# Vector-engine schedule and scratch halves for the bonus and gate factors of the second RWKV token tile

A Trainium2 kernel in raw Bass, reviewed for correctness before it was run.

## The reference

~~~python
import jax
import jax.numpy as jnp
from jax import lax
import numpy as np
D_MODEL = 1024
BATCH = 1
SEQ = 256
DEPTH = 2
CHUNK = 64
NORM_EPS = 1e-6
ROPE_BASE = 10000.0
RET_HEADS = 4
RET_DK = 128
RET_DV = 128
RET_QK_W = RET_HEADS * RET_DK
RET_W = RET_HEADS * RET_DV
RET_GN_EPS = 1e-5
RWKV_HEAD = 64
RWKV_HEADS = 8
RWKV_W = RWKV_HEADS * RWKV_HEAD
RWKV_DECAY_LORA = 64
RWKV_AAA_LORA = 64
RWKV_GATE_LORA = 160
RWKV_GN_EPS = 64e-5
RWKV_SPLITS = (RWKV_W, 2 * RWKV_W, 3 * RWKV_W, 3 * RWKV_W + RWKV_DECAY_LORA, 3 * RWKV_W + RWKV_DECAY_LORA + RWKV_AAA_LORA)
RWKV_COLS = 3 * RWKV_W + RWKV_DECAY_LORA + RWKV_AAA_LORA + RWKV_GATE_LORA
MLA_HEADS = 8
MLA_Q_LORA = 256
MLA_KV_LORA = 128
MLA_NOPE = 64
MLA_ROPE = 32
MLA_V = 64
MLA_W = MLA_HEADS * MLA_V
Q_BLOCK = 128
N_BRANCH = 3
BRANCH_W = 512
IN_SIZES = (RET_QK_W, RET_QK_W, RET_W, RET_W, RWKV_COLS, MLA_Q_LORA, MLA_KV_LORA + MLA_ROPE, N_BRANCH * D_MODEL)
IN_SPLITS = tuple(np.cumsum(IN_SIZES)[:-1].tolist())
IN_COLS = sum(IN_SIZES)
D_FF = 2816
N_EXPERTS = 8
TOP_K = 2
D_FF_EXPERT = 3584
N_DENSE = (DEPTH + 1) // 2
N_MOE = DEPTH // 2
kernel_name = "hybrid_retention_rwkv7_mla_moe_encoder"
def rms_norm(x, g):
    xf = x.astype(jnp.float32)
    y = xf * lax.rsqrt(jnp.mean(xf * xf, axis=-1, keepdims=True) + NORM_EPS)
    return (y * g.astype(jnp.float32)).astype(x.dtype)
def group_norm(x, eps):
    xc = x - jnp.mean(x, axis=-1, keepdims=True)
    return xc * lax.rsqrt(jnp.mean(xc * xc, axis=-1, keepdims=True) + eps)
def rope_tables(positions, dim):
    inv_freq = 1.0 / (ROPE_BASE ** (jnp.arange(0, dim, 2, dtype=jnp.float32) / dim))
    ang = positions.astype(jnp.float32)[..., None] * inv_freq
    return jnp.cos(ang), jnp.sin(ang)
def apply_rope(x, cos, sin):
    x1, x2 = jnp.split(x, 2, axis=-1)
    c = cos[:, :, None, :]
    s = sin[:, :, None, :]
    return jnp.concatenate([x1 * c - x2 * s, x1 * s + x2 * c], axis=-1).astype(x.dtype)
def token_shift(p):
    return jnp.pad(p, ((0, 0), (1, 0), (0, 0)))[:, :-1]
def retention_mix(q, k, v, g, cos, sin):
    f32 = jnp.float32
    B, S, _ = q.shape
    N, H = S // CHUNK, RET_HEADS
    q = apply_rope(q.reshape(B, S, H, RET_DK), cos, sin).astype(f32)
    k = apply_rope(k.reshape(B, S, H, RET_DK), cos, sin).astype(f32) * (RET_DK ** -0.5)
    v = v.reshape(B, S, H, RET_DV).astype(f32)
    log_gamma = jnp.log(1.0 - 2.0 ** (-5.0 - jnp.arange(H, dtype=f32)))
    idx = jnp.arange(CHUNK, dtype=f32)
    intra = jnp.exp(log_gamma[:, None, None] * jnp.abs(idx[:, None] - idx[None, :]))
    q_decay = jnp.exp(log_gamma[None, :] * (idx[:, None] + 1.0))
    k_decay = jnp.exp(log_gamma[None, :] * (CHUNK - 1.0 - idx[:, None]))
    chunk_decay = jnp.exp(log_gamma * CHUNK)
    qc = q.reshape(B, N, CHUNK, H, RET_DK)
    kc = k.reshape(B, N, CHUNK, H, RET_DK)
    vc = v.reshape(B, N, CHUNK, H, RET_DV)
    scores = jnp.einsum('bnihd,bnjhd->bnhij', qc, kc) * intra
    o = jnp.einsum('bnhij,bnjhe->bnihe', scores, vc)
    kv = jnp.einsum('bnjhd,bnjhe->bnhde', kc * k_decay[:, :, None], vc)
    def step(state, kv_n):
        return state * chunk_decay[None, :, None, None] + kv_n, state
    _, prev = lax.scan(step, jnp.zeros((B, H, RET_DK, RET_DV), f32), jnp.moveaxis(kv, 1, 0))
    prev = jnp.moveaxis(prev, 0, 1)
    o = o + jnp.einsum('bnihd,bnhde->bnihe', qc, prev) * q_decay[:, :, None]
    o = group_norm(o.reshape(B, S, H, RET_DV), RET_GN_EPS).reshape(B, S, RET_W)
    return o * jax.nn.silu(g.astype(f32))
def rwkv7_mix(p, mu, w0, w2, a0, a2, g2, k_k, k_a, r_k, lnx_w):
    f32 = jnp.float32
    B, S, _ = p.shape
    p = p.astype(f32)
    xs = p + (token_shift(p) - p) * mu.astype(f32)
    r, k, v, xw, xa, xg = jnp.split(xs, RWKV_SPLITS, axis=-1)
    w_log = -jax.nn.softplus(-(w0.astype(f32) + jnp.tanh(xw) @ w2.astype(f32))) - 0.5
    decay = jnp.exp(-jnp.exp(w_log))
    a = jax.nn.sigmoid(a0.astype(f32) + xa @ a2.astype(f32))
    g = jax.nn.sigmoid(xg) @ g2.astype(f32)
    shp = (B, S, RWKV_HEADS, RWKV_HEAD)
    kk = (k * k_k.astype(f32)).reshape(shp)
    kk = kk * lax.rsqrt(jnp.sum(kk * kk, axis=-1, keepdims=True) + 1e-12)
    k = k * (1.0 + (a - 1.0) * k_a.astype(f32))
    r, k, v, decay, a = (t.reshape(shp) for t in (r, k, v, decay, a))
    b = kk * a
    def step(state, inp):
        r_t, w_t, k_t, v_t, kk_t, b_t = inp
        sa = -jnp.einsum('bhvk,bhk->bhv', state, kk_t)
        state = state * w_t[:, :, None, :] + sa[..., None] * b_t[:, :, None, :] + v_t[..., None] * k_t[:, :, None, :]
        return state, jnp.einsum('bhvk,bhk->bhv', state, r_t)
    seq = tuple(jnp.moveaxis(t, 1, 0) for t in (r, decay, k, v, kk, b))
    _, y = lax.scan(step, jnp.zeros((B, RWKV_HEADS, RWKV_HEAD, RWKV_HEAD), f32), seq)
    y = jnp.moveaxis(y, 0, 1)
    y = group_norm(y, RWKV_GN_EPS) * lnx_w.astype(f32).reshape(RWKV_HEADS, RWKV_HEAD)
    y = y + jnp.sum(r * k * r_k.astype(f32), axis=-1, keepdims=True) * v
    return y.reshape(B, S, RWKV_W) * g
def mla_mix(qa, kva, q_norm, w_qb, kv_norm, w_kvb, cos, sin):
    B, S, _ = qa.shape
    q = (rms_norm(qa, q_norm) @ w_qb).reshape(B, S, MLA_HEADS, MLA_NOPE + MLA_ROPE)
    q_nope = q[..., :MLA_NOPE]
    q_pe = apply_rope(q[..., MLA_NOPE:], cos, sin)
    c_kv, k_pe = kva[..., :MLA_KV_LORA], kva[..., MLA_KV_LORA:]
    kv = (rms_norm(c_kv, kv_norm) @ w_kvb).reshape(B, S, MLA_HEADS, MLA_NOPE + MLA_V)
    k_nope, v = kv[..., :MLA_NOPE], kv[..., MLA_NOPE:]
    k_pe = apply_rope(k_pe[:, :, None, :], cos, sin)[:, :, 0, :]
    scale = (MLA_NOPE + MLA_ROPE) ** -0.5
    outs = []
    for i in range(S // Q_BLOCK):
        q0, k_end = i * Q_BLOCK, (i + 1) * Q_BLOCK
        s = (jnp.einsum('bqhd,bkhd->bhqk', q_nope[:, q0:k_end], k_nope[:, :k_end])
             + jnp.einsum('bqhr,bkr->bhqk', q_pe[:, q0:k_end], k_pe[:, :k_end])).astype(jnp.float32) * scale
        q_chunk = (q0 + np.arange(Q_BLOCK)) // CHUNK
        k_chunk = np.arange(k_end) // CHUNK
        s = jnp.where(k_chunk[None, :] <= q_chunk[:, None], s, -1e30)
        pr = jax.nn.softmax(s, axis=-1).astype(v.dtype)
        outs.append(jnp.einsum('bhqk,bkhe->bqhe', pr, v[:, :k_end]))
    return jnp.concatenate(outs, axis=1).reshape(B, S, MLA_W)
def swiglu(h, wg, wu, wd):
    return (jax.nn.silu(h @ wg) * (h @ wu)) @ wd
def moe_swiglu(h, router, wg, wu, wd):
    logits = (h @ router).astype(jnp.float32)
    top_v, top_i = lax.top_k(logits, TOP_K)
    top_w = jax.nn.softmax(top_v, axis=-1)
    comb = jnp.sum(jax.nn.one_hot(top_i, N_EXPERTS, dtype=jnp.float32) * top_w[..., None], axis=-2)
    out = jnp.zeros(h.shape, jnp.float32)
    for e in range(N_EXPERTS):
        out = out + comb[..., e:e + 1] * swiglu(h, wg[e], wu[e], wd[e]).astype(jnp.float32)
    return out.astype(h.dtype)
def setup_inputs(seed: int = 0) -> dict:
    key = jax.random.key(seed)
    ks = iter(jax.random.split(key, 40))
    f32 = jnp.float32
    def nrm(shape, scale):
        return jax.random.normal(next(ks), shape, f32) * scale
    def gain(shape):
        return 1.0 + nrm(shape, 0.05)
    L = DEPTH
    x = nrm((BATCH, SEQ, D_MODEL), 1.0)
    start = jax.random.randint(next(ks), (BATCH, 1), 0, 4096, dtype=jnp.int32)
    positions = start + jnp.arange(SEQ, dtype=jnp.int32)[None, :]
    rwkv_w0 = jnp.linspace(-6.5, -1.5, RWKV_W, dtype=f32)[None, :] + nrm((L, RWKV_W), 0.1)
    return {
        'x': x,
        'positions': positions,
        'attn_norm': gain((L, D_MODEL)),
        'w_in': nrm((L, D_MODEL, IN_COLS), D_MODEL ** -0.5),
        'rwkv_mu': jax.random.uniform(next(ks), (L, RWKV_COLS), f32),
        'rwkv_w0': rwkv_w0,
        'rwkv_w2': nrm((L, RWKV_DECAY_LORA, RWKV_W), 0.1),
        'rwkv_a0': nrm((L, RWKV_W), 0.1),
        'rwkv_a2': nrm((L, RWKV_AAA_LORA, RWKV_W), RWKV_AAA_LORA ** -0.5),
        'rwkv_g2': nrm((L, RWKV_GATE_LORA, RWKV_W), RWKV_GATE_LORA ** -0.5),
        'rwkv_k_k': 0.85 + nrm((L, RWKV_W), 0.05),
        'rwkv_k_a': gain((L, RWKV_W)),
        'rwkv_r_k': nrm((L, RWKV_HEADS, RWKV_HEAD), 0.1),
        'rwkv_lnx_w': gain((L, RWKV_W)),
        'mla_q_norm': gain((L, MLA_Q_LORA)),
        'mla_w_qb': nrm((L, MLA_Q_LORA, MLA_HEADS * (MLA_NOPE + MLA_ROPE)), MLA_Q_LORA ** -0.5),
        'mla_kv_norm': gain((L, MLA_KV_LORA)),
        'mla_w_kvb': nrm((L, MLA_KV_LORA, MLA_HEADS * (MLA_NOPE + MLA_V)), MLA_KV_LORA ** -0.5),
        'w_branch': nrm((L, N_BRANCH, BRANCH_W, D_MODEL), BRANCH_W ** -0.5),
        'w_o': nrm((L, D_MODEL, D_MODEL), D_MODEL ** -0.5),
        'ffn_norm': gain((L, D_MODEL)),
        'ffn_w_gate': nrm((N_DENSE, D_MODEL, D_FF), D_MODEL ** -0.5),
        'ffn_w_up': nrm((N_DENSE, D_MODEL, D_FF), D_MODEL ** -0.5),
        'ffn_w_down': nrm((N_DENSE, D_FF, D_MODEL), D_FF ** -0.5),
        'moe_router': nrm((N_MOE, D_MODEL, N_EXPERTS), D_MODEL ** -0.5),
        'moe_w_gate': nrm((N_MOE, N_EXPERTS, D_MODEL, D_FF_EXPERT), D_MODEL ** -0.5),
        'moe_w_up': nrm((N_MOE, N_EXPERTS, D_MODEL, D_FF_EXPERT), D_MODEL ** -0.5),
        'moe_w_down': nrm((N_MOE, N_EXPERTS, D_FF_EXPERT, D_MODEL), D_FF_EXPERT ** -0.5),
        'final_norm': gain((D_MODEL,)),
    }
def reference(x, positions, attn_norm, w_in, rwkv_mu, rwkv_w0, rwkv_w2, rwkv_a0, rwkv_a2, rwkv_g2,
              rwkv_k_k, rwkv_k_a, rwkv_r_k, rwkv_lnx_w, mla_q_norm, mla_w_qb, mla_kv_norm, mla_w_kvb,
              w_branch, w_o, ffn_norm, ffn_w_gate, ffn_w_up, ffn_w_down, moe_router, moe_w_gate,
              moe_w_up, moe_w_down, final_norm):
    B, S, _ = x.shape
    dt = x.dtype
    cos_ret, sin_ret = rope_tables(positions, RET_DK)
    cos_mla, sin_mla = rope_tables(positions, MLA_ROPE)
    h = x
    for l in range(DEPTH):
        hn = rms_norm(h, attn_norm[l])
        p = hn @ w_in[l]
        rq, rk, rv, rg, pw, qa, kva, gl = jnp.split(p, IN_SPLITS, axis=-1)
        y_ret = retention_mix(rq, rk, rv, rg, cos_ret, sin_ret)
        y_rwkv = rwkv7_mix(pw, rwkv_mu[l], rwkv_w0[l], rwkv_w2[l], rwkv_a0[l], rwkv_a2[l], rwkv_g2[l],
                           rwkv_k_k[l], rwkv_k_a[l], rwkv_r_k[l], rwkv_lnx_w[l])
        y_mla = mla_mix(qa, kva, mla_q_norm[l], mla_w_qb[l], mla_kv_norm[l], mla_w_kvb[l], cos_mla, sin_mla)
        ys = jnp.stack([y_ret.astype(dt), y_rwkv.astype(dt), y_mla.astype(dt)], axis=2)
        branch = jnp.einsum('bsnc,ncd->bsnd', ys, w_branch[l])
        gates = jax.nn.sigmoid(gl.reshape(B, S, N_BRANCH, D_MODEL))
        merged = jnp.sum(gates * branch, axis=2)
        h = h + (merged @ w_o[l]).astype(dt)
        hn = rms_norm(h, ffn_norm[l])
        if l % 2 == 0:
            f = swiglu(hn, ffn_w_gate[l // 2], ffn_w_up[l // 2], ffn_w_down[l // 2])
        else:
            f = moe_swiglu(hn, moe_router[l // 2], moe_w_gate[l // 2], moe_w_up[l // 2], moe_w_down[l // 2])
        h = h + f.astype(dt)
    return rms_norm(h, final_norm)
_drawn_inputs = setup_inputs
def setup_inputs(seed=0):
    import zlib
    import numpy as np
    out = dict(_drawn_inputs(seed))
    spreads = {}
    factors = {}
    for name, (base, spread) in spreads.items():
        noise = np.random.default_rng([zlib.crc32(name.encode()), seed]).standard_normal(out[name].shape)
        drawn = base * np.exp(spread * noise) if base else spread * noise
        out[name] = jnp.asarray(drawn.astype(out[name].dtype))
    for name, factor in factors.items():
        out[name] = (out[name] * factor).astype(out[name].dtype)
    return out
~~~

## The kernel before

This version passed the check below.

Parts that the change does not touch are left out, as marked.

~~~python
import numpy as np
import concourse.bass as bass
from concourse import mybir
F32 = mybir.dt.float32
I32 = mybir.dt.int32
ALU = mybir.AluOpType
ACT = mybir.ActivationFunctionType
AX = mybir.AxisListType
P = 128
SEQ, D, DEPTH, CHUNK = 256, 1024, 2, 64
T = SEQ // P
KD = D // P
RH, RW = 4, 512
NH, HD, W = 8, 64, 512
LORA = 288
RWCOLS = 3 * W + LORA
NOPE, ROPE, QK = 64, 32, 96
MLAC = 256 + 160
DFF, NE, FE = 2816, 8, 3584
DECAY = float(np.exp(-0.5))
EPS = 1e-6
RING = 3
BANKS = 8
SLOT = 4096
F32R = mybir.dt.float32r
HALF = SLOT // 2
PARTS = 3
QUARTER = SLOT // 4
QUARTERS = 24
G_PLACE = [0, 1, 2, 4] + [0, 1, 2, 3] * 3 + [0, 1, 2, 0] + [2, 0] * 2
DIAG = 16
C_RET, C_RWKV, C_MLA, C_GATE = 0, 2048, 2048 + RWCOLS, 2048 + RWCOLS + MLAC
def constants():
# ... lines 34 to 62 left out
    c["slots"] = np.tile(np.arange(P, dtype=np.float64), (P, 1))
    f32 = np.float32
    inv = [f32(1.0) / (f32(10000.0) ** (np.arange(0, d, 2, dtype=f32) / f32(d))) for d in (128, ROPE)]
    c["inv_freq"] = np.tile(np.concatenate(inv), (P, 1))
    c["experts"] = np.tile(np.arange(NE, dtype=np.float64), (P, 1))
    c["earlier"] = np.tile((np.arange(NE)[None, :] < np.arange(NE)[:, None]).reshape(1, -1), (P, 1))
# ... lines 69 to 74 left out
CONST_AT, CONST = constants()
LEVELS = int(np.log2(CHUNK // DIAG))
VECTORS = ["mu", "w0", "a0", "k_k", "k_a", "r_k", "lnx"]
VEC_AT = {"mu": (0, RWCOLS)}
for _n, _v in enumerate(VECTORS[1:]):
    VEC_AT[_v] = (RWCOLS + _n * W, W)
VEC_COLS = RWCOLS + 6 * W
GAIN_COLS = DEPTH * (2 * KD + 3)
TWO_PI = [6.28125]
# ... lines 84 to 86 left out
ROUND = 1.5 * 2 ** 23
BRANCHES = (0, 2, 1)
# ... lines 89 to 101 left out
IN_PANELS = [(C_RWKV + 1536, LORA), (C_RWKV, 512), (C_RWKV + 512, 512), (C_RWKV + 1024, 512),
             (0, 512), (512, 512), (1024, 512), (1536, 512), (C_MLA, MLAC)]
FFN_COLS = [512] * 5 + [256]
PAIRED = [4 * e + hp for hp in range(4) for e in range(2)]
def layer_jobs(l):
    A, V = "act", "vec"
# ... lines 108 to 156 left out
def moe_jobs():
    A, V = "act", "vec"
# ... lines 159 to 165 left out
JOBS = layer_jobs(0) + layer_jobs(1)
JOB_AT = {n: i for i, (n, _) in enumerate(JOBS)}
# ... lines 168 to 179 left out
BANK_OF, BEFORE = place_jobs()
PAIR = moe_jobs()
PAIR_AT = {n: i for i, (n, _) in enumerate(PAIR)}
# ... lines 183 to 193 left out
PAIR_BANK, PAIR_BEFORE = place_pair()
PANELS = panels()
AHEAD = 4
PAIRS = NE // 2
EP = 21
HALVES = 14 + 13
SURE = NE
SLOTS = 7
# ... lines 202 to 220 left out
class Signals:
    def __init__(self, nc):
# ... lines 223 to 301 left out
        self.state_ready = new("state_ready")
        self.rwkv_done = new("rwkv_done")
        self.y_pairs_done = new("y_pairs_done")
        self.route_exp = new("route_exp")
# ... lines 306 to 318 left out
def build(nc, x, positions, all_gains, w_in, rwkv_mu, rwkv_w0, rwkv_w2, rwkv_a0, rwkv_a2, rwkv_g2, rwkv_k_k,
# ... lines 320 to 354 left out
    E = at[0] + -(at[0] + VEC_COLS * 4) % even
# ... lines 356 to 360 left out
    prev = sb("prev", [P, T, RWCOLS])
    kk = sb("kk", [P, T, W], where=scratch)
    tmp = sb("tmp", [P, T, W], where=scratch + 4096)
    ab = sb("ab", [P, T, W], where=scratch + 8192)
    ld = sb("ld", [P, T, W])
    ec_at = at[0]
    ec = sb("ec", [P, T, W])
    enc = sb("enc", [P, T, W])
    gg = sb("gg", [P, T, W])
    y_rwkv = sb("y_rwkv", [P, T, W], where=hn_at)
    qa = sb("qa", [P, T, MLAC])
    B = at[0]
# ... lines 373 to 402 left out
    nw = sb("nw", [P, 4, P], where=B + 47104)
    st = sb("st", [P, 3, 4, HD], where=B + 49152)
    merged = sb("merged", [P, T, D], where=B)
    sigs = [sb(f"sig{n}", [P, 2, T, 512], where=w) for n, w in enumerate((E, E + 8192, ec_at))]
# ... lines 407 to 427 left out
    X = E
# ... lines 429 to 448 left out
    ey_rows = nc.dram_tensor("ey_rows", [(SURE + 4) * P, D], F32, kind="Internal").ap()
# ... lines 450 to 468 left out
    banks = [nc.alloc_psum_tensor(f"bank{i}", [P, 512], F32) for i in range(BANKS)]
    s = Signals(nc)
    x_loaded = [nc.alloc_semaphore(f"x{t}_loaded") for t in range(T)]
    half_loaded = [nc.alloc_semaphore(f"half{i}_loaded") for i in range(SLOTS)]
    slot_loaded = [nc.alloc_semaphore(f"slot{i}_loaded") for i in range(RING)]
    shift_loaded = [nc.alloc_semaphore(f"shift{j}_loaded") for j in range(4)]
    freed = {"act": s.freed_act, "vec": s.freed_vec}
    FR = {e: freed_count(len(JOBS) - 1, e) for e in freed}
    NP = len(PAIR)
    PF = {e: pair_freed(NP - 1, e) for e in freed}
    ITEM_FR = PF["act"] // 2
    LOOP_FR = {"act": FR["act"], "vec": FR["vec"] + AHEAD}
    NPAN = len(PANELS)
# ... lines 482 to 495 left out
    FIRST_FFN = next(m for m, p in enumerate(PANELS) if p[0] == "ffn_gate")
# ... lines 497 to 499 left out
    NIN = 2 * len(IN_PANELS)
# ... lines 501 to 538 left out
    SC_BANK = [banks[PAIR_BANK[f"gx{n}"]] for n in range(4)]
# ... lines 540 to 649 left out
    def _(pool):
# ... lines 651 to 655 left out
        G = nc.gpsimd
# ... lines 657 to 737 left out
    def _(act):
        own = Own(act, "act", s.act_step, s.freed_act)
        A = nc.scalar
# ... lines 741 to 756 left out
        for l in range(DEPTH):
# ... lines 758 to 839 left out
            own.step(A.activation(stat[:, 2, 0:4], stat[:, 2, 0:4], ACT.Sqrt), s.knroot_ready)
            copy_out(f"g0.{l}", gg[:, 0, :])
            own.step(A.activation(gx_hi[:], hnT[:], ACT.Copy), s.gx_hi_ready)
            copy_out(f"g1.{l}", gg[:, 1, :])
            for t in range(T):
                for q in range(2):
# ... lines 846 to 918 left out
            def turned_tile(t):
# ... lines 920 to 923 left out
                else:
                    own.step(A.activation(yT1_hi[:, :, tok], turned, ACT.Copy))
                    own.free(A.activation(tmp[:, 1, :], b[:], ACT.Copy), f"yT1{t}.{l}")
            def merged_out(t):
                for u in range(2):
# ... lines 929 to 942 left out
            for t in range(T):
# ... lines 944 to 978 left out
                for e in range(2):
                    copy_out(f"Y{t}{e}.{l}", y_rwkv[:, t, :].rearrange("p (a b d) -> p a b d", a=4, b=2)[:, :, e, :],
                             256)
            gate(10)
# ... lines 983 to 1116 left out
    def _(pe):
        M, TR = nc.tensor.matmul, nc.tensor.transpose
# ... lines 1119 to 1169 left out
        for l in range(DEPTH):
# ... lines 1171 to 1294 left out
            read_out(pe, f"mT13.{l}")
            scan_in = ((kk, 0), (pr, 0), (ab, 0), (pr, 512))
            def turn_mixer_inputs(t):
                for hp in range(4):
# ... lines 1299 to 1361 left out
            for t in range(T):
# ... lines 1363 to 1439 left out
                for c, ch in enumerate(chunks):
                    for hp in range(4):
                        for e in range(2):
                            ins = M(bs[c][64 * e:64 * e + 64, CHUNK * hp:CHUNK * hp + CHUNK],
                                    kk[ch, t, (2 * hp + e) * 64:(2 * hp + e) * 64 + 64], xt[ch, 4 * e + hp, :],
                                    start=True, stop=True)
                    done(ins)
# ... lines 1447 to 1468 left out
                if t:
                    pe.wait_ge(s.rwkv_done, T * l + 1)
                    transpose_tile(f"yT10.{l}", y_rwkv, 0, 0, 4)
                    correction(2)
                else:
# ... lines 1474 to 1554 left out
            last_branch(1, 0)
            pe.wait_ge(s.rwkv_done, T * (l + 1))
            transpose_tile(f"yT11.{l}", y_rwkv, 1, 0, 4)
            gate_units(93, 94)
            gate_units(95, 96)
# ... lines 1560 to 1761 left out
    def _(dve):
        own = Own(dve, "vec", s.vec_step, s.freed_vec)
        V = nc.vector
# ... lines 1765 to 1777 left out
        def add_to_h(job, t, u):
            b = product(dve, job)
            hs = h[:, t, 512 * u:512 * u + 512]
            free(tt(hs, b[:], hs, ALU.add), job)
        def group_variance(y, squares, c0, width, eps):
            mean, var = stat[:, 3, c0:c0 + 8], stat[:, 4, c0:c0 + 8]
            v = y.rearrange("p t (g e) -> p (t g) e", e=width)
# ... lines 1785 to 1812 left out
        for l in range(DEPTH):
# ... lines 1814 to 1866 left out
                                                op1=ALU.add))
                    settle()
                half_pi, pi = float(np.float32(np.pi / 2)), 3.1415925
                turn = rope_tmp[:, 0:160].rearrange("p (t n) -> p t n", t=T)
                step(V.tensor_scalar(turn, sinT[:], half_pi, -2 * np.pi, ALU.is_gt, ALU.mult))
                settle()
                step(V.scalar_tensor_tensor(out=cosT[:], in0=sinT[:], scalar=half_pi, in1=turn, op0=ALU.add, op1=ALU.add))
                settle()
                step(V.tensor_scalar(cosT[:], cosT[:], -pi, pi, ALU.max, ALU.min))
                step(V.tensor_scalar(sinT[:], sinT[:], -pi, pi, ALU.max, ALU.min), s.angles_ready)
            for j, (a, b_) in enumerate(((1536, RWCOLS), (0, 512), (512, 1024), (1024, 1536))):
                p_, old = pr[:, :, a:b_], prev[:, :, a:b_]
                in_lo(5 + 3 * j)
                dve.wait_ge(shift_loaded[j], 48 * (l + 1))
                step(tt(old, old, p_, ALU.subtract))
                in_lo(6 + 3 * j)
                settle()
                dve.wait_ge(s.mu_loaded, 16 * (l + 1))
                step(tt(old, old, each(VEC("mu", a, b_)), ALU.mult))
                in_lo(7 + 3 * j)
                settle()
                step(tt(p_, p_, old, ALU.add), None if j else s.xs_ready)
            settle()
            r, k, v = (pr[:, :, 512 * i:512 * i + 512] for i in range(3))
            dve.wait_ge(s.vec_loaded, 16 * 6 * (l + 1))
            step(tt(kk[:], k, each(VEC("k_k")), ALU.mult))
            in_lo(17)
            settle()
            step(tt(tmp[:], kk[:], kk[:], ALU.mult))
            settle()
            step(V.reduce_sum(stat[:, 1, :], tmp[:].rearrange("p t (g e) -> p (t g) e", e=HD), AX.X))
            settle()
            step(V.tensor_scalar(stat[:, 1, :], stat[:, 1, :], 1e-12, None, ALU.add))
            dve.wait_ge(s.qa_sumsq, 4 * (l + 1))
            lat = stat[:, 2, 0:4].rearrange("p (t q) -> p t q", t=T)
            step(V.tensor_scalar(lat[:, :, 0], lat[:, :, 0], 1.0 / 256, EPS, ALU.mult, ALU.add))
            step(V.tensor_scalar(lat[:, :, 1], lat[:, :, 1], 1.0 / 128, EPS, ALU.mult, ALU.add), s.knsq_ready)
            dve.wait_ge(s.knroot_ready, l + 1)
            step(V.reciprocal(stat[:, 1, :], stat[:, 1, :]))
            step(V.reciprocal(stat[:, 2, 0:4], stat[:, 2, 0:4]))
            settle()
            for t in range(T):
                step(V.tensor_scalar(qa[:, t, 0:256], qa[:, t, 0:256], stat[:, 2, 2 * t:2 * t + 1], None, ALU.mult))
                step(V.tensor_scalar(qa[:, t, 256:384], qa[:, t, 256:384], stat[:, 2, 2 * t + 1:2 * t + 2], None,
                                     ALU.mult), s.qa_ready if t else None)
            for t in range(T):
                b = product(dve, f"z{t}.{l}")
                free(tt(ld[:, t, :], b[:], VEC("w0"), ALU.add), f"z{t}.{l}")
                b = product(dve, f"a{t}.{l}")
                free(tt(ab[:, t, :], b[:], VEC("a0"), ALU.add), f"a{t}.{l}")
            kg = kk[:].rearrange("p t (g e) -> p (t g) e", e=HD)
            step(tt(kg, kg, wide(stat[:, 1, :], HD), ALU.mult))
            dve.wait_ge(s.gx_hi_ready, l + 1)
            step(tt(gx_lo[:], hnT[:], gx_hi[:].bitcast(F32), ALU.subtract), s.gx_lo_ready)
            def g_low(n):
                if n < 4 or n > 15:
                    dve.wait_ge(s.act_g_hi_ready, 12 * l + (n if n < 4 else n - 12) + 1)
                else:
                    dve.wait_ge(s.pool_g_hi_ready, 12 * l + n - 3)
                step(tt(g_quarter(l, n, ring_lo), g_quarter(l, n), g_hi[G_PLACE[n]][:].bitcast(F32), ALU.subtract),
                     s.g_lo_ready)
            settle()
            for i in range(RH):
                b = product(dve, f"sR{i}.{l}")
                step(tt(sR[:, i, 0:256], b[:, 0:256], C("ret_mask", 256 * i, 256 * i + 256), ALU.mult))
                free(tt(sR[:, i, 256:384], b[:, 256:384], C("ret_mask", 256 * i, 256 * i + 128), ALU.mult),
                     f"sR{i}.{l}")
            dve.wait_ge(s.decay_sig_ready, l + 1)
            step(V.tensor_scalar(ld[:], ld[:], -DECAY, None, ALU.mult), s.logd_ready)
            dve.wait_ge(s.rate_sig_ready, l + 1)
            step(V.scalar_tensor_tensor(out=tmp[:], in0=ab[:], scalar=-1.0, in1=each(VEC("k_a")), op0=ALU.add,
                                        op1=ALU.mult))
            step(tt(ab[:], ab[:], kk[:], ALU.mult))
            settle()
            step(V.scalar_tensor_tensor(out=k, in0=tmp[:], scalar=1.0, in1=k, op0=ALU.add, op1=ALU.mult))
            settle()
            step(tt(tmp[:], r, k, ALU.mult))
            settle()
            step(tt(tmp[:], tmp[:], each(VEC("r_k")), ALU.mult))
            settle()
            step(V.reduce_sum(stat[:, 5, :], tmp[:].rearrange("p t (g e) -> p (t g) e", e=HD), AX.X), s.vec_used)
            g_low(0)
            read_out(dve, f"oR1.{l}")
            settle()
            group_variance(y_ret[:], tmp[:], 0, P, 1e-5)
            g_low(1)
            dve.wait_ge(s.product_ready, JOB_AT[f"pc.{l}"] + 1)
            for t in range(T):
                b = banks[BANK_OF[f"cum{t}.{l}"]]
                dve.wait_ge(s.exps_ready, T * l + t + 1)
                step(tt(ld[:, t, :], b[:], ld[:, t, :], ALU.subtract), s.cex_ready)
            g_low(2)
            read_out(dve, f"cum1.{l}")
            step(tt(kk[:], kk[:], ld[:], ALU.mult))
            step(tt(r, r, ec[:], ALU.mult))
            step(tt(ab[:], ab[:], enc[:], ALU.mult))
            g_low(3)
            step(tt(k, k, enc[:], ALU.mult), s.scan_in_ready)
            g_low(4)
            g_low(5)
            for i in range(NH + 2):
                if i < NH:
                    b = product(dve, f"sM{i}.{l}")
                    if i > 1:
                        dve.wait_ge(s.product_ready, JOB_AT[f"pT{i - 2}.{l}"] + 1)
                    sc = float(QK) ** -0.5
                    m = sm[:, i % 2, :]
                    step(V.scalar_tensor_tensor(out=m[:, 0:128], in0=b[:, 0:128], scalar=sc, in1=C("mla_mask"),
                                                op0=ALU.mult, op1=ALU.add))
                    step(V.tensor_scalar(m[:, 128:256], b[:, 128:256], sc, None, ALU.mult))
                    free(V.scalar_tensor_tensor(out=m[:, 256:384], in0=b[:, 256:384], scalar=sc, in1=C("mla_mask"),
                                                op0=ALU.mult, op1=ALU.add), f"sM{i}.{l}")
                    settle()
                    step(V.reduce_max(smax[:, i, 0:1], m[:, 0:128], AX.X))
                    step(V.reduce_max(smax[:, i, 1:2], m[:, 128:384], AX.X))
                    settle()
                    step(V.tensor_scalar(smax[:, i, :], smax[:, i, :], -1.0, None, ALU.mult), s.masked_ready)
                if i <= NH:
                    g_low(6 + i)
                if i == 1:
                    group_scale(y_ret[:], 0, P, 3 * l)
                if i == 2:
                    dve.wait_ge(s.silu_g_ready, l + 1)
                    step(tt(y_ret[:], y_ret[:], raw[:, 3, :, :], ALU.mult), s.ret_done)
                if i > 1:
                    j = i - 2
                    dve.wait_ge(s.prob_ready, NH * l + j + 1)
                    step(V.reciprocal(den[:, j, :], den[:, j, :]))
                    b = product(dve, f"oM{j}.{l}")
                    settle()
                    free(tt(y_mla[:, :, 64 * j:64 * j + 64], b[:, 0:128].rearrange("p (t e) -> p t e", t=T),
                            wide(den[:, j, :], HD), ALU.mult), f"oM{j}.{l}")
            g_low(7 + NH)
            def gated(n, u, t):
                b = product(dve, f"br{n}{u}{t}.{l}")
                gate = sigs[n][:, u, t, :]
                read_out(dve, f"gt{4 * BRANCHES.index(n) + 2 * u + t}.{l}")
                free(tt(gate, b[:], gate, ALU.mult), f"br{n}{u}{t}.{l}")
                return gate
            def add_gated(n, u, t):
                gate, total = gated(n, u, t), sigs[0][:, u, t, :]
                settle()
                return tt(total, total, gate, ALU.add)
            def tile_variance(t):
                read_out(dve, f"Y{t}1.{l}")
                group_variance(y_rwkv[:, t:t + 1, :], (tmp if t else kk)[:, 0:1, :], 8 * t, HD, 64e-5)
            def turned_low(t):
                tok = slice(t * P, (t + 1) * P)
                lo, hi = yT1_lo[:, :, tok], yT1_hi[:, :, tok].bitcast(F32)
                if t:
                    b = product(dve, f"yT1{t}.{l}")
                    dve.wait_ge(s.last_y_hi_ready, l + 1)
                    free(tt(lo, b[:].rearrange("p (c n) -> p c n", c=4), hi, ALU.subtract), f"yT1{t}.{l}")
                else:
                    read_out(dve, f"yT1{t}.{l}")
                    step(tt(lo, tmp[:, 1, :].rearrange("p (c n) -> p c n", c=4), hi, ALU.subtract), s.k_x_lo_ready)
            def merged_low(t):
                dve.wait_ge(s.k_x_hi_ready, 4 * l + 2 * t + 2)
                for u in range(2):
                    part = slice(4 * u, 4 * u + 4), slice(t * P, (t + 1) * P)
                    step(tt(gT_lo[:, part[0], part[1]], gT[:, part[0], part[1]],
                            gT_hi[:, part[0], part[1]].bitcast(F32), ALU.subtract), s.m_lo_ready)
            def finish_tile(t):
                one = slice(t, t + 1)
                group_scale(y_rwkv[:, one, :], 8 * t, HD, 3 * l + 1 + t)
                y, bonus = y_rwkv[:, t, :], kk[:, 0, :]
                if t:
                    step(tt(y, y, tmp[:, 1, :], ALU.add), s.rwkv_done)
                    return
                step(tt(y, y, VEC("lnx"), ALU.mult))
                step(tt(bonus.rearrange("p (g e) -> p g e", e=HD), v[:, t, :].rearrange("p (g e) -> p g e", e=HD),
                        wide(stat[:, 5, 8 * t:8 * t + 8], HD), ALU.mult))
                settle()
                step(tt(y, y, bonus, ALU.add))
                settle()
                step(tt(y, y, gg[:, t, :], ALU.mult), s.rwkv_done)
            def last_factors():
                bonus, gate_ = tmp[:, 1, :], gg[:, 1, :]
                step(tt(bonus.rearrange("p (g e) -> p g e", e=HD), v[:, 1, :].rearrange("p (g e) -> p g e", e=HD),
                        wide(stat[:, 5, 8:16], HD), ALU.mult))
                settle()
                step(tt(bonus, bonus, gate_, ALU.mult))
                settle()
                step(tt(gate_, gate_, VEC("lnx"), ALU.mult))
            for t in range(T):
                if t:
                    g_low(19)
                    tile_variance(0)
                for i in PAIRED:
                    b = product(dve, f"M{t}{i}.{l}")
                    free(tt(m1[:, i, :], b[:, 0:4 * CHUNK], C("pair_mask"), ALU.mult), f"M{t}{i}.{l}")
                settle()
                for c0 in range(0, P, 2 * DIAG):
                    q = slice(c0, c0 + 2 * DIAG)
                    step(V.tensor_copy(pairs32[q, :, :], m1[q, :, c0 % CHUNK:c0 % CHUNK + 2 * DIAG]))
                settle()
                step(V.scalar_tensor_tensor(out=blocks[:], in0=pairs32[:, :, 0:DIAG], scalar=C("block_parity", 0, 1),
                                            in1=each(C("in_block"), NH), op0=ALU.mult, op1=ALU.add))
                settle()
                step(V.scalar_tensor_tensor(out=blocks[:], in0=pairs32[:, :, DIAG:2 * DIAG],
                                            scalar=C("block_parity", 1, 2), in1=blocks[:], op0=ALU.mult, op1=ALU.add))
                settle()
                for g in range(2):
                    four = slice(4 * g, 4 * g + 4)
                    step(tt(rows_of[:, four, :].rearrange("p h (i j) -> p (h i) j", j=DIAG),
                            wide(blocks[:, four, :].rearrange("p h i -> p (h i)"), DIAG),
                            each(C("in_block"), 4 * DIAG), ALU.mult), s.blocks_ready)
                step(V.tensor_copy(xc[:], each(C("in_block"), NH)))
                gated(0, t, t)
                if t:
                    finish_tile(0)
                read_out(dve, f"B{t}{NH // 2 - 1}.{l}")
                settle()
                for i in range(1, DIAG):
                    step(tt(xterm[:, :, 0:i + 1], rows_of[:, :, DIAG * i:DIAG * i + i + 1], xc[:, :, 0:i + 1], ALU.mult))
                    settle()
                    step(V.reduce_sum(xc[:, :, i], xterm[:, :, 0:i + 1], AX.X))
                    settle()
                for g in range(2):
                    four = slice(4 * g, 4 * g + 4)
                    step(tt(xt[:, four, :].rearrange("p h (k i) -> p h k i", i=DIAG),
                            xc[:, four, :].unsqueeze(2).to_broadcast([P, 4, CHUNK // DIAG, DIAG]),
                            C("chunk_block").rearrange("p (k i) -> p k i", i=DIAG).unsqueeze(1)
                            .to_broadcast([P, 4, CHUNK // DIAG, DIAG]), ALU.mult), s.x_ready)
                if t:
                    step(add_gated(2, 1, 0))
                else:
                    g_low(16)
                for lv in range(LEVELS):
                    for g in range(2):
                        four = slice(4 * g, 4 * g + 4)
                        b = product(dve, f"T{t}{lv}{g}.{l}")
                        free(tt(t1[:, four, :], b[:, 0:4 * CHUNK].rearrange("p (i n) -> p i n", i=4),
                                each(C("levels", lv * CHUNK, lv * CHUNK + CHUNK), 4), ALU.mult), f"T{t}{lv}{g}.{l}")
                    for g in range(2):
                        four = slice(4 * g, 4 * g + 4)
                        for x_, name in ((xi, "X"), (xt, "XT")):
                            if name == "X" and lv == LEVELS - 1:
                                continue
                            b = product(dve, f"{name}{t}{lv}{g}.{l}")
                            free(tt(x_[:, four, :], b[:, 0:4 * CHUNK].rearrange("p (i n) -> p i n", i=4), x_[:, four, :],
                                    ALU.add), f"{name}{t}{lv}{g}.{l}")
                if t:
                    g_low(20)
                    step(add_gated(2, 0, 1))
                    g_low(21)
                    turned_low(0)
                else:
                    g_low(17)
                    gated(0, 0, 1)
                for n in (2 * t, 2 * t + 1):
                    o = slice(64 * (n % 2), 64 * (n % 2) + 64)
                    if n == 2 * t:
                        read_out(dve, f"U{t}.{l}")
                    if n:
                        for e in range(2):
                            b = product(dve, f"dU{n}{e}.{l}")
                            u_ = uu[o, t, :].rearrange("p (a b d) -> p a b d", a=4, b=2)[:, :, e, :]
                            free(tt(u_, b[o, 0:256].rearrange("p (a d) -> p a d", a=4), u_, ALU.add),
                                 f"dU{n}{e}.{l}")
                    if n == 1:
                        step(add_gated(2, 0, 0))
                    if n > 1:
                        g_low(20 + n)
                    if n == 3:
                        step(add_gated(2, 1, 1))
                    if n < 3:
                        b = product(dve, f"S{n + 1}.{l}")
                        sn = b[:, 0:256].rearrange("p (a d) -> p a d", a=4)
                        dec = wide(decay_end[:, t, :, n % 2], HD)
                        if n == 0:
                            free(V.tensor_copy(st[:, 0, :, :], sn), f"S{n + 1}.{l}")
                        else:
                            free(tt(st[:, n, :, :], sn, st[:, n - 1, :, :], ALU.add), f"S{n + 1}.{l}")
                        settle()
                        step(tt(st[:, n, :, :], st[:, n, :, :], dec, ALU.mult), s.state_ready)
                    if n == 0:
                        g_low(18)
                        gated(0, 1, 0)
            last_factors()
            tile_variance(1)
            step(tt(y_rwkv[:, 1, :], y_rwkv[:, 1, :], gg[:, 1, :], ALU.mult))
            finish_tile(1)
            def merge(u, t):
                gate, total = gated(1, u, t), sigs[0][:, u, t, :]
                settle()
                step(tt(merged[:, t, 512 * u:512 * u + 512], total, gate, ALU.add), s.merged_done)
            parts = [gated(1, u, 0) for u in range(2)]
            turned_low(1)
            settle()
            for u in range(2):
                step(tt(merged[:, 0, 512 * u:512 * u + 512], sigs[0][:, u, 0, :], parts[u], ALU.add), s.merged_done)
            merge(0, 1)
            merge(1, 1)
            merged_low(0)
            for n in (6, 7):
                dve.wait_ge(s.k_hi_ready, 8 * l + n + 1)
                step(tt(k_quarter(l, n, ring_lo)[0], k_quarter(l, n)[0], k_hi[n][:].bitcast(F32), ALU.subtract),
                     s.vec_k_lo_ready)
            def ffn_low(q):
                src, width = ffn_half(q)
                dve.wait_ge(s.f_hi_ready, q + 1)
                lo, _ = ffn_half(q, ring_lo)
                step(tt(lo, src, f_hi[:, q % 4, 0:width].bitcast(F32), ALU.subtract), s.f_lo_ready)
            if l == 0:
                ffn_low(0)
                ffn_low(1)
            if l == 0:
                V.tensor_copy(smax[:, 1, :], smax[:, 0, :]).then_inc(s.lo_ready, SLOTS)
            fx = fxT if l == 0 else hnT
            def fx_low(t, u):
                four, tok = slice(4 * u, 4 * u + 4), slice(t * P, (t + 1) * P)
                dve.wait_ge(s.f_x_hi_ready, 2 * t + u + 1)
                step(tt(fx_lo[:, four, tok], fxT[:, four, tok], fx_hi[:, four, tok].bitcast(F32), ALU.subtract),
                     s.f_x_lo_ready)
            if l == 0:
                dve.wait_ge(s.gain_loaded, 16)
            add_to_h(f"o00.{l}", 0, 0)
            merged_low(1)
            add_to_h(f"o10.{l}", 0, 1)
            for r in range(2 if l else 0):
                dve.wait_ge(s.hi_ready, r + 1)
                first_half(r)
            add_to_h(f"o01.{l}", 1, 0)
            for u in range(2):
                transposed("fT", l, 1, 0, u, fx)
            for u in range(2 if l == 0 else 0):
                fx_low(0, u)
            norm_variance(2 * l + 1, 0)
            if l:
                norm_factor(2 * l + 1, 0)
                normed_low(0)
            add_to_h(f"o11.{l}", 1, 1)
            for u in range(2):
                transposed("fT", l, 1, 1, u, fx)
                if l == 0:
                    fx_low(1, u)
            norm_variance(2 * l + 1, 1)
            if l:
                norm_factor(2 * l + 1, 1)
                normed_low(1)
            if l == 0:
                for q in range(2, 36):
                    ffn_low(q)
                    if q == 2:
                        for t in range(T):
                            norm_factor(1, t)
                    if q % 4 == 1 and 5 <= q <= 21 or q == 24:
                        j = min((q - 5) // 4 + q // 24, 5)
                        w_ = FFN_COLS[j]
                        blocked = lambda a: a.rearrange("p (c n) -> p n c", n=P)
                        rowed = lambda a: a.rearrange("p (n c) -> p n c", n=P)
                        for t in range(T):
                            b = product(dve, f"fu{j}{t}.0")
                            read_out(dve, f"fg{j}{t}.0")
                            free(V.scalar_tensor_tensor(out=blocked(hm[:, j % 2, t, 0:w_]), in0=rowed(b[:, 0:w_]),
                                                        scalar=factor(1, t), in1=rowed(sg[:, j % 2, t, 0:w_]),
                                                        op0=ALU.mult, op1=ALU.mult), f"fu{j}{t}.0")
                    if q % 4 == 2 and 10 <= q <= 30:
                        j = (q - 10) // 4
                        k = FFN_COLS[j] // P
                        for t in range(T):
                            b = product(dve, f"hT{j}{t}.0")
                            dve.wait_ge(s.f_x_hi_ready, 4 + T * j + t + 1)
                            tok = slice(t * P, (t + 1) * P)
                            free(tt(hmT_lo[:, 4 * j:4 * j + k, tok],
                                    b[:, 0:k * P].rearrange("p (c n) -> p c n", c=k),
                                    hmT_hi[:, 4 * j:4 * j + k, tok].bitcast(F32), ALU.subtract), f"hT{j}{t}.0")
        R = lambda i: rt[:, i, :, :]
        b = product(dve, "router.1")
        dve.wait_ge(s.factor_ready, T * 4)
        free(tt(R(0), b[:, 0:T * NE].rearrange("p (t e) -> p t e", t=T), wide(stat[:, 0, T * 3:T * 4], NE), ALU.mult),
             "router.1")
        theirs = R(0).unsqueeze(2).to_broadcast([P, T, NE, NE])
        own_one = R(0).unsqueeze(3).to_broadcast([P, T, NE, NE])
        lower = C("earlier").rearrange("p (e f) -> p e f", e=NE).unsqueeze(1).to_broadcast([P, T, NE, NE])
        settle()
        step(tt(higher[:], theirs, own_one, ALU.is_gt))
        step(tt(equal[:], theirs, own_one, ALU.is_equal))
        settle()
        step(tt(equal[:], equal[:], lower, ALU.mult))
        settle()
        step(tt(higher[:], higher[:], equal[:], ALU.add))
        settle()
        step(V.reduce_sum(R(4), higher[:], AX.X))
        settle()
        step(V.tensor_scalar(R(8), R(4), 1.5, None, ALU.is_lt), s.mask_ready)
        top = stat[:, 7, :].rearrange("p (a t) -> p a t", t=T)
        for i in range(2):
            step(V.tensor_scalar(R(2 + i), R(4), float(i), None, ALU.is_equal))
        settle()
        for i in range(2):
            step(tt(R(6 + i), R(2 + i), R(0), ALU.mult))
        settle()
        for i in range(2):
            step(V.reduce_sum(top[:, i, :], R(6 + i), AX.X))
        settle()
        step(tt(stat[:, 6, 0:2], top[:, 1, :], top[:, 0, :], ALU.subtract), s.route_diff)
        b = product(dve, "rank.1")
        step(tt(R(5), b[:, 0:T * NE].rearrange("p (t e) -> p t e", t=T), R(8), ALU.mult))
        settle()
        for i in range(3):
            step(V.tensor_scalar(spos[:, i, :, :], R(5), -1.0 - P * i, None, ALU.add))
        f = it_f[0:1, :]
        over = rt[:, 9, 0, :]
        free(V.tensor_scalar(over, b[:, 16:24], P + 0.5, None, ALU.is_gt), "rank.1")
        def select(*columns):
            for k, column in enumerate(columns):
                for t in range(T):
                    sp_ = spos[:].rearrange("p i t e -> p (i t e)")[:, bass.ds(column + NE * t, 1)]
                    ins = V.tensor_scalar(sel[:, t, P * k:P * k + P], C("slots"), sp_, None, ALU.is_equal)
            ins.then_inc(s.sel_ready, 1)
        def weigh(column):
            for t in range(T):
                cb_ = comb[:].rearrange("p i t e -> p (i t e)")[:, bass.ds(column + NE * t, 1)]
                V.tensor_copy(weight[:, 0, t:t + 1], cb_)
        settle()
        select(0, 1)
        step(V.tensor_scalar(f[:, 8:16], C("experts")[0:1, :], -1.0, 8.0, ALU.mult, ALU.add))
        settle()
        step(tt(f[:, 8:16], f[:, 8:16], over[0:1, :], ALU.mult))
        step(V.reduce_sum(f[:, 56:57], over[0:1, :], AX.X))
        settle()
        step(V.max(f[:, 16:24], f[:, 8:16]))
        settle()
# ... lines 2292 to 2347 left out
        XH = 2 * 7 + 4
# ... lines 2349 to 2450 left out
_INS = ["x", "positions", "gains", "w_in", "rwkv_mu", "rwkv_w0", "rwkv_w2", "rwkv_a0", "rwkv_a2", "rwkv_g2",
# ... lines 2452 to 2461 left out
def kernel(**inputs):
# ... lines 2463 to 2466 left out
    for name in _INS:
# ... lines 2468 to 2472 left out
        args.append(nc.dram_tensor(f"{name}_dram", a.shape, mybir.dt.from_np(a.dtype), kind="ExternalInput").ap())
    arrays["const_dram"] = CONST
    args.append(nc.dram_tensor("const_dram", CONST.shape, F32, kind="ExternalInput").ap())
    args.append(nc.dram_tensor("out_dram", (1, SEQ, D), F32, kind="ExternalOutput").ap())
# ... lines 2477 to 2480 left out
~~~

## The change

The factors that finish the second RWKV tile (bonus times gate, and gate times `lnx`) do not depend on the scan's output. They are therefore computed inside the last chunk loop, at `n == 2`, instead of after it. This takes three vector operations and their waits off the tail between the scan's last product and `rwkv_done`. The two halves of `tmp` swap roles: the bonus lives in half 0, and half 1 serves as the squares buffer of the second tile's group norm.

~~~diff
--- before.py
+++ after.py
@@ -2008,9 +2008,9 @@
                 settle()
                 return tt(total, total, gate, ALU.add)
             def tile_variance(t):
                 read_out(dve, f"Y{t}1.{l}")
-                group_variance(y_rwkv[:, t:t + 1, :], (tmp if t else kk)[:, 0:1, :], 8 * t, HD, 64e-5)
+                group_variance(y_rwkv[:, t:t + 1, :], (tmp if t else kk)[:, t:t + 1, :], 8 * t, HD, 64e-5)
             def turned_low(t):
                 tok = slice(t * P, (t + 1) * P)
                 lo, hi = yT1_lo[:, :, tok], yT1_hi[:, :, tok].bitcast(F32)
                 if t:
@@ -2030,9 +2030,9 @@
                 one = slice(t, t + 1)
                 group_scale(y_rwkv[:, one, :], 8 * t, HD, 3 * l + 1 + t)
                 y, bonus = y_rwkv[:, t, :], kk[:, 0, :]
                 if t:
-                    step(tt(y, y, tmp[:, 1, :], ALU.add), s.rwkv_done)
+                    step(tt(y, y, tmp[:, 0, :], ALU.add), s.rwkv_done)
                     return
                 step(tt(y, y, VEC("lnx"), ALU.mult))
                 step(tt(bonus.rearrange("p (g e) -> p g e", e=HD), v[:, t, :].rearrange("p (g e) -> p g e", e=HD),
                         wide(stat[:, 5, 8 * t:8 * t + 8], HD), ALU.mult))
@@ -2040,9 +2040,9 @@
                 step(tt(y, y, bonus, ALU.add))
                 settle()
                 step(tt(y, y, gg[:, t, :], ALU.mult), s.rwkv_done)
             def last_factors():
-                bonus, gate_ = tmp[:, 1, :], gg[:, 1, :]
+                bonus, gate_ = tmp[:, 0, :], gg[:, 1, :]
                 step(tt(bonus.rearrange("p (g e) -> p g e", e=HD), v[:, 1, :].rearrange("p (g e) -> p g e", e=HD),
                         wide(stat[:, 5, 8:16], HD), ALU.mult))
                 settle()
                 step(tt(bonus, bonus, gate_, ALU.mult))
@@ -2125,8 +2125,10 @@
                             free(tt(u_, b[o, 0:256].rearrange("p (a d) -> p a d", a=4), u_, ALU.add),
                                  f"dU{n}{e}.{l}")
                     if n == 1:
                         step(add_gated(2, 0, 0))
+                    if n == 2:
+                        last_factors()
                     if n > 1:
                         g_low(20 + n)
                     if n == 3:
                         step(add_gated(2, 1, 1))
@@ -2142,9 +2144,8 @@
                         step(tt(st[:, n, :, :], st[:, n, :, :], dec, ALU.mult), s.state_ready)
                     if n == 0:
                         g_low(18)
                         gated(0, 1, 0)
-            last_factors()
             tile_variance(1)
             step(tt(y_rwkv[:, 1, :], y_rwkv[:, 1, :], gg[:, 1, :], ALU.mult))
             finish_tile(1)
             def merge(u, t):
~~~

## The check

The check is the build for the chip, then a run in the instruction-level simulator with its race detector on. The run must end, and the outputs must be finite and agree with the reference within bounds. The ways it can end:

A. it passes
B. a data race: two accesses to the same memory (SBUF, PSUM or DRAM) that nothing orders, a PSUM bank conflict among them
C. a semaphore race: a wait that different increments can meet, or an increment or clear that is not ordered with a wait and can change what the wait sees
D. deadlock or hang: instructions wait on each other for ever, whether the build finds the cycle, the simulator stops, or the run times out
E. NaN or inf turns up in an output or on the way
F. wrong values: finite, but they differ from the reference by more than the check allows
G. a read of memory that was never written or still holds another tile's data, or an access out of bounds
H. the build refuses the kernel: no space, an operand or instruction that the hardware rules do not allow, or a check of the builder such as low-precision accumulation
I. the chip stops the program with an error

## The review, before the run

**Trip count.** The loop is `for n in (2 * t, 2 * t + 1)`, so `n == 2` occurs only at t = 1 and once per layer. `last_factors()` still runs exactly once per layer. The in-place `gate_ *= lnx` is neither doubled nor skipped.

**tmp[:, 1, :].**
- ACT writes it in `A.activation(tmp[:, 1, :], b[:], ACT.Copy)`, and that same instruction frees `yT10`.
- DVE reads it in `turned_low(0)`, after `read_out(dve, f"yT1{t}.{l}")` and before the chunk loop.
- The new writer is the squares buffer of `tile_variance(1)`, after the loop. It is later on the same engine, with several `settle()` calls between.
- The old code also wrote this half from DVE after the loop, so the ACT-to-DVE ordering is unchanged in kind.

**tmp[:, 0, :].**
- The previous visible DVE use is `group_variance(y_ret[:], tmp[:], ...)`, far earlier.
- The new write is the first operation of `last_factors` at n = 2. It is read by `bonus * gate_` after a `settle()`, and by `finish_tile(1)` at the end.
- `tile_variance(1)` now squares into the other half, so the bonus survives. `tile_variance(0)` and `finish_tile(0)` still use `kk[:, 0, :]`, because `t:t + 1` is `0:1` there.
- All three edits agree: bonus written in half 0, bonus read in half 0, squares in half 1.

**Operands read earlier than before.**
- `v[:, 1, :]` got its final value in the token-shift step; the later matmul traffic only reads it.
- `stat[:, 5, 8:16]` was completed at `vec_used`.
- `gg[:, 1, :]` was copied out by ACT before its next tile-1 use. DVE passed `decay_sig_ready` long before the chunk loop.
- `lnx` sits at columns 4384 to 4896 of the vector block, bytes 17536 to 19584. If that block starts at E, the gate buffers `E` and `E + 8192` end at 16384 and miss it. An earlier read is only safer against the next layer's reload.
- `finish_tile(0)` uses `gg[:, 0, :]`, so scaling half 1 early does not touch it.

**Same-engine hazards.** `gate_` is read by `bonus * gate_`, then settled, then written. Its next reader is the multiply after `tile_variance(1)`, with further settles between. The settle after the S3 product in the same trip covers it as well.

**Semaphores and deadlock.** `last_factors` carries no cross-engine signal, no `product` and no `free`. Its `settle()` calls wait only on earlier DVE steps. It delays `g_low(22)` and S3 by three operations but adds no new wait on another engine. Counts of `g_lo_ready`, `state_ready` and `rwkv_done` are unchanged.

**Shapes and numerics.** `tmp[:, 1:2, :]` has the shape of `tmp[:, 0:1, :]`, and every operand still starts at partition 0. The arithmetic keeps its order: y times (gate·lnx), group scale, plus bonus·gate. The values should not change.

**Least trusted place.** The early write to `tmp[:, 0, :]` deserves the least trust, because `tmp` lies at `scratch + 4096` and the placement of other buffers is not shown.
- Before, the first tile-1 write to this half came after `read_out(dve, f"Y{t}1.{l}")`. Now it comes before Y11.
- A 2 KiB buffer sharing this half and read by PE until Y11 would now race.
- A 4 KiB hi-part buffer over all of `tmp` is a milder worry. ACT already overwrites half 1 after `yT10`, and DVE reaches n = 2 only after that copy, so such a buffer is likely dead by then, though this speaks only for half 1.
- The end of life also moves. Half 0 is now read until the `rwkv_done` step, where half 1 was before. A user of the region ordered behind `rwkv_done` is safe for either half.
- No visible line gives half 0 another user in this window.

Chances: A 0.80, B 0.10, C 0.01, D 0.02, E 0.01, F 0.04, G 0.01, H 0.01, I 0.00.

Forecast: A

## The result

The version passed the check. It also gave the right result on a Trainium2 chip.

## An earlier try

An earlier version of this change failed with a data race:

~~~text
RaceCondition: Single-core race (core 0)
READ(yT0_116) without proper synchronization with prior op WRITE(tmp_72) which is DVE instruction #247, but this READ is only synchronized with DVE instructions through #245.
Prior Instruction I-12309 : DVE TensorTensor wait:S[vec_step]>=130 out=[dt.float32@tmp_72_set:[[1024, 128], [1, 512]]] in=[dt.float32@tmp_72_set:[[1024, 128], [1, 512]], dt.float32@gg_77_set+512:[[1024, 128], [1, 512]]] op=AluOpType.mult  update:S[vec_step]++1
Current Instruction I-4802 :  PE Matmult wait:S[freed_act]>=79 out=[dt.float32@bank4_set:[[512, 128], [1, 512]]] in=[dt.float32@ring_66_set+512:[[12288, 128], [1, 512]], dt.float32@yT0_116_set:[[1024, 128], [1, 128]]] start_tensor_calc=True stop_tensor_calc=False tile_size=(128, 128) tile_position=(0, 0) 
~~~

From that version to this one:

~~~diff
--- before.py
+++ after.py
@@ -2003,19 +2003,19 @@
                 read_out(dve, f"gt{4 * BRANCHES.index(n) + 2 * u + t}.{l}")
                 free(tt(gate, b[:], gate, ALU.mult), f"br{n}{u}{t}.{l}")
                 return gate
             def add_gated(n, u, t):
                 gate, total = gated(n, u, t), sigs[0][:, u, t, :]
                 settle()
                 return tt(total, total, gate, ALU.add)
             def tile_variance(t):
                 read_out(dve, f"Y{t}1.{l}")
-                group_variance(y_rwkv[:, t:t + 1, :], kk[:, 0:1, :], 8 * t, HD, 64e-5)
+                group_variance(y_rwkv[:, t:t + 1, :], (tmp if t else kk)[:, t:t + 1, :], 8 * t, HD, 64e-5)
             def turned_low(t):
                 tok = slice(t * P, (t + 1) * P)
                 lo, hi = yT1_lo[:, :, tok], yT1_hi[:, :, tok].bitcast(F32)
                 if t:
                     b = product(dve, f"yT1{t}.{l}")
                     dve.wait_ge(s.last_y_hi_ready, l + 1)
                     free(tt(lo, b[:].rearrange("p (c n) -> p c n", c=4), hi, ALU.subtract), f"yT1{t}.{l}")
                 else:
                     read_out(dve, f"yT1{t}.{l}")
@@ -2108,31 +2108,32 @@
                                     ALU.add), f"{name}{t}{lv}{g}.{l}")
                 if t:
                     g_low(20)
                     step(add_gated(2, 0, 1))
                     g_low(21)
                     turned_low(0)
                 else:
                     g_low(17)
                     gated(0, 0, 1)
-                    last_factors()
                 for n in (2 * t, 2 * t + 1):
                     o = slice(64 * (n % 2), 64 * (n % 2) + 64)
                     if n == 2 * t:
                         read_out(dve, f"U{t}.{l}")
                     if n:
                         for e in range(2):
                             b = product(dve, f"dU{n}{e}.{l}")
                             u_ = uu[o, t, :].rearrange("p (a b d) -> p a b d", a=4, b=2)[:, :, e, :]
                             free(tt(u_, b[o, 0:256].rearrange("p (a d) -> p a d", a=4), u_, ALU.add),
                                  f"dU{n}{e}.{l}")
                     if n == 1:
                         step(add_gated(2, 0, 0))
+                    if n == 2:
+                        last_factors()
                     if n > 1:
                         g_low(20 + n)
                     if n == 3:
                         step(add_gated(2, 1, 1))
                     if n < 3:
                         b = product(dve, f"S{n + 1}.{l}")
                         sn = b[:, 0:256].rearrange("p (a d) -> p a d", a=4)
                         dec = wide(decay_end[:, t, :, n % 2], HD)
                         if n == 0:
~~~

## Which parts matter

Each of these was run through the same check:

- the change without its part at lines 2012 to 2012 (from `group_variance(y_rwkv[:, t:t + 1, :], (tmp if t else kk)[:, 0:1, :], 8`) of the kernel before: gave wrong values ("output 0 (1, 256, 1024): relative error 9.981e-01 (under 2e-2 is asked for); farthest at (0, 185, 830): -4.3691511154174805 for 1.964694619178772")
- the change without its part at lines 2034 to 2034 (from `step(tt(y, y, tmp[:, 1, :], ALU.add), s.rwkv_done)`) of the kernel before: gave wrong values ("output 0 (1, 256, 1024): relative error 9.981e-01 (under 2e-2 is asked for); farthest at (0, 185, 830): -4.3691511154174805 for 1.964694619178772")
- the change without its part at lines 2044 to 2044 (from `bonus, gate_ = tmp[:, 1, :], gg[:, 1, :]`) of the kernel before: failed with a data race ("RaceCondition: Single-core race (core 0) / WRITE(tmp_72) without proper synchronization with prior op READ(tmp_72) which is DVE instruction #335, but this WRITE is only synchronized with DVE instructions through #332. / Prior Instruction I-12486 : DVE TensorTensor wait:S[freed_act]>=101 out=[dt.float32r@yT1_lo_119_set:[[1024, 128], [256, 4], [1, 128]]] in=[dt.float32@tmp_72_set+512:[[1024, 128], [1, 512]], dt.float32@yT1_hi_118_set:[[1024, 128], [256, 4], [1, 128]]] op=AluOpType.subtract  update:S[k_x_lo_ready]++1")

## Why

**The buffer under `tmp`.** The earlier try rules out one earlier place for the new call. Its race report shows `WRITE(tmp_72)`, a DVE multiply with `gg_77_set+512`, against a PE `READ(yT0_116)`. So `yT0`, whose printed row step is 1024 fp32, shares bytes with half 0 of `tmp`. The bonus was already in half 0 in that try, and `last_factors()` stood at t = 0 just after `gated(0, 0, 1)`.

`yT0` appears to feed the branch-0 products, and DVE waits for each of those in `gated`, through `b = product(dve, f"br{n}{u}{t}.{l}")`. In code order the four waits are:

- `gated(0, t, t)` at t = 0, which is br000.
- `gated(0, 0, 1)`, which is br001.
- `gated(0, 1, 0)` at n = 0, which is br010.
- `gated(0, t, t)` at t = 1, which is br011.

The earlier try wrote after two of the four. The passing version writes at n = 2, after all four, so the PE reads of those products are complete by then. The reported read has `yT0` at offset 0 and `ring_66_set+512`, which fits br010. The layout lines are left out, so that match is an inference.

**Why the bonus is in half 0.** `turned_low(0)` reads `tmp[:, 1, :]` shortly before n = 2. Between it and `last_factors()` stand only a `read_out` and the two `dU` additions, with no `settle()`. The run without the part at line 2044 put the bonus back in half 1. It raced against that read, DVE instruction #335, because the write was ordered only through #332. Half 0 avoids the conflict. The squares of `tile_variance(1)` use half 1 only after the loop, past the `settle()` calls in the n = 2 trip and the one inside `add_gated(2, 1, 1)`.

**Keeping the bonus alive.** As in the kernel before, the bonus exists before `tile_variance(1)` runs, so squares and bonus need different halves, and `finish_tile(1)` must read the bonus half.

- Without the part at line 2012, the squares overwrite the bonus in half 0, and the final add reads them there.
- Without the part at line 2034, the final add reads half 1, where the squares are.

Both slips add the same squares. This explains why both runs report the same error, 9.981e-01, at the same element, row 185, which is in tile 1.

**`gg` and `lnx`.** `gate_` is read by `bonus * gate_`. A `settle()` follows before `step(tt(gate_, gate_, VEC("lnx"), ALU.mult))`. `finish_tile(0)` uses `gg[:, 0, :]`, so the early scaling of half 1 does not reach it. A version without that `settle()` was not run.

**Signals.** `last_factors` runs once per layer, at n = 2, and signals no other engine by name, so the cross-engine counts do not change.

**Not settled.** The definitions of `settle`, `product` and `yT0`'s address are left out. No run isolates the move to n = 2 from the half swap. Whether the change saves time is not shown.

## On a chip

This version also gave the right result on a Trainium2 chip, so the pass is not left to the simulator alone. A right result on a chip does not by itself prove the ordering of `tmp`; that rests on the code's waits and the race detector. The Trainium skill's page "VectorE: DVE Perf Modes" reports that a vector operation can read stale data from the operation just before it when no semaphore stands between them, so the first `settle()` inside `last_factors`, between the write of the bonus and its read, matters there too. The second orders a read of `gate_` before a write, which that report does not cover.

## The review in hindsight

The forecast was right. One step it rested on was following the three roles together: "bonus written in half 0, bonus read in half 0, squares in half 1". The runs at lines 2012 and 2034 confirm that these must agree.

The review also named the right place of least trust, the write to `tmp[:, 0, :]`. Its "4 KiB hi-part buffer over all of `tmp`" resembles `yT0`, which the earlier try shows to overlap half 0. It answered that worry only indirectly, through ACT's overwrite of half 1, which does not speak for half 0. The waits for a direct argument were in visible code: the four `gated(0, ...)` waits, all passed before n = 2. The address of `yT0` is left out, so the alias could not have been named.

One real gap remains. The review listed the `turned_low(0)` read and the later squares with settles between, but did not say why the halves had to swap. Between that read and n = 2 there is no `settle()`, so a bonus left in half 1 would race, as the run without line 2044 shows.

## What to carry to other kernels

When work moves earlier in a schedule, list every buffer that shares bytes with its output, and count which readers the engine has already waited for at the new point. Here two of four waits gave a race and four of four passed. Check same-engine accesses as well: an unsettled read a few instructions earlier was reported as a race when the output stayed in its old half. When two scratch halves swap roles, change the writer, the reader and the other user together, since leaving either of two parts out gave finite wrong values with no race reported.
